# A change to a kernel

A Trainium2 kernel in Tile. Each change is traced through the code before it is run; then its result is given, and at the end why.

## The inputs

From the reference program:

~~~python
D_MODEL = 1024
BATCH = 1
SEQ = 256
DEPTH = 1
CHUNK = 64
SB_BLOCK = 128
SB_HEADS = 8
SB_HEAD_DIM = 64
SB_WIDTH = SB_HEADS * SB_HEAD_DIM
RET_HEADS = 8
RET_QK_DIM = 64
RET_V_DIM = 128
RET_QK_WIDTH = RET_HEADS * RET_QK_DIM
RET_V_WIDTH = RET_HEADS * RET_V_DIM
IN_COLS = 3 * SB_WIDTH + 2 * RET_QK_WIDTH + 2 * RET_V_WIDTH
N_BRANCHES = 2
ROPE_BASE = 10000.0
N_GROUPS = 4
EXPERTS_PER_GROUP = 4
N_EXPERTS = N_GROUPS * EXPERTS_PER_GROUP
TOP_K_IN_GROUP = 2
D_FF_EXPERT = 512
EPS = 1e-6
DEPTH_2 = 2
CTX_LEN = 256
GRID_W = 64
HEAD_DIM = 64
N_MOD = 9
D_FF = 2816
NEG_INF = -1e30
NA_HEADS = 4
NA_WIN_H_MAX = 8
NA_WIN_W = 16
NA_QCB = 16
NA_KCB = 32
NA_WIDTH = NA_HEADS * HEAD_DIM
POOL_WINDOWS = (2, 4, 8, 16)
POOL_GROUPS = 4
POOL_WIDTH = 256
POOL_GC = POOL_WIDTH // POOL_GROUPS
GQA_Q_HEADS = 8
GQA_KV_HEADS = 2
GQA_GROUP = GQA_Q_HEADS // GQA_KV_HEADS
GQA_QB = 128
GQA_Q_WIDTH = GQA_Q_HEADS * HEAD_DIM
GQA_KV_WIDTH = GQA_KV_HEADS * HEAD_DIM
ROPE_THETA = 10000.0
def setup_inputs(seed=0):
    out = dict(first_inputs(seed))
    for name, value in second_inputs(seed + 1).items():
        if name != "x":
            out[name + "_2"] = value
    return out
def setup_inputs(seed=0):
    import zlib
    import numpy as np
    out = dict(_drawn_inputs(seed))
    spreads = {}
    factors = {'b_gate': 4.472,
     'ret_norm_g': 8.0,
     'b_group_router': 8.0,
     'b_expert_router': 4.138,
     'norm_final_g': 2.752,
     'na_rpb_2': 21.489,
     'q_norm_g_2': 8.0,
     'k_norm_g_2': 8.0,
     'norm_ffn_g': 2.675}
    for name, (base, spread) in spreads.items():
        noise = np.random.default_rng([zlib.crc32(name.encode()), seed]).standard_normal(out[name].shape)
        drawn = base * np.exp(spread * noise) if base else spread * noise
        out[name] = __import__('jax').numpy.asarray(drawn.astype(out[name].dtype))
    for name, factor in factors.items():
        out[name] = (out[name] * factor).astype(out[name].dtype)
    return out
~~~

## The kernel

This version passes the check below. Parts that the changes do not touch are left out, as marked.

~~~python
from contextlib import ExitStack
import numpy as np
import concourse.bass as bass
import concourse.tile as tile
from concourse import mybir
F32 = mybir.dt.float32
F32R = mybir.dt.float32r
I32 = mybir.dt.int32
AF = mybir.ActivationFunctionType
ALU = mybir.AluOpType
AX = mybir.AxisListType
PSUM = bass.MemoryType.PSUM
D = 1024
KD = 8
S = 256
T2 = 512
# ... lines 17 to 22 stand in the diff
    "norm_ffn_g", "w_group_router", "b_group_router", "w_expert_router", "b_expert_router",
    "w_exp_gate", "w_exp_up", "w_exp_down", "norm_final_g", "c_2", "ctx_2", "c_ctx_2", "w_ada_2",
    "b_ada_2", "norm_g_2", "ffn1_up_2", "ffn1_down_2", "ffn2_up_2", "ffn2_down_2", "w_in_2",
    "w_out_2", "na_rpb_2", "pool_w_2", "pool_scale_2", "q_norm_g_2", "k_norm_g_2", "final_g_2",
]
def shape_constants():
    f4 = np.float32
# ... lines 30 to 70 left out
        same = (s_ // 64) == (t_ // 64)
# ... lines 72 to 75 left out
    pc = np.zeros((128, 2, 256), f4)
    for j in range(2):
        for m in range(128):
# ... lines 79 to 81 left out
            pc[m, j] = (1.0 / (hi - lo)).astype(f4)
    qc = 63 - p % 64
    kc = np.arange(64)
    c0 = np.clip(qc - 8, 0, 48)
    ok = (kc[None, :] >= c0[:, None]) & (kc[None, :] < c0[:, None] + 16)
# ... lines 87 to 92 left out
    before = (p[:, None] < p[None, :]).astype(f4)
# ... lines 94 to 97 left out
    c["k_pool"] = pc.reshape(128, 512)
# ... lines 99 to 104 left out
    slot = np.tile(np.arange(64, dtype=f4), (128, 1))
# ... lines 106 to 112 left out
def vec_rows(inputs):
    rows = []
    for name, n in VECS:
# ... lines 116 to 118 left out
        rows.append(a.reshape(n, 128))
    return np.ascontiguousarray(np.concatenate(rows, axis=0))
class Stop(Exception):
    pass
def body(tc, I, out, probe=None):
    with ExitStack() as ctx:
        try:
            Builder(tc, I, out, ctx, probe).run()
        except Stop:
            pass
def weave(main, side, n):
    for _ in main:
        for _ in range(n):
            if next(side, None) is None:
                break
    for _ in side:
        pass
def blend(main, side, n):
    due = 0.0
    for _ in main:
        due += n
        while due >= 1.0:
            next(side, None)
            due -= 1.0
    for _ in side:
        pass
class Builder:
    def __init__(self, tc, I, out, ctx, probe):
        self.tc, self.I, self.out, self.ctx, self.probe = tc, I, out, ctx, probe
        self.nc = tc.nc
        self.const = self.pool("const", 1)
        self.raw = self.pool("raw", 3)
# ... lines 151 to 157 stand in the diff
        return self.tc.tile_pool(name=name, bufs=bufs, reuse_waits="tile")
    def mm(self, name="mm"):
        return self.ps.tile([128, 512], F32, tag="mm", name=name, bufs=4)
    def a2(self, name="a2"):
        return self.ps.tile([128, 2, 512], F32, tag="a2", name=name, bufs=2)
    def s512(self, name="sc"):
        return self.scr.tile([128, 512], F32, tag="s", name=name)
    def small(self, shape, name, dt=F32):
        return self.scr.tile(shape, dt, tag="sm_" + name, name=name, bufs=2)
    def dump(self, name, ap):
        if self.probe and name == self.probe[0]:
            self.nc.sync.dma_start(self.probe[1], ap)
            raise Stop
    def rawtile(self):
        p = self.raw
# ... lines 173 to 179 stand in the diff
        v = self.rawtile()[:, :k * cols].rearrange("p (k c) -> p k c", c=cols)
        self.nc.sync.dma_start(v, src)
        return v
    def rows(self, w, r0, k, c0, cols):
        return self.load(w[r0:r0 + 128 * k, c0:c0 + cols].rearrange("(k p) c -> p k c", p=128), k, cols)
    def split_w(self, v):
        k, cols = v.shape[1], v.shape[2]
        r = lambda t: t[:, :k * cols].rearrange("p (k c) -> p k c", c=cols)
        wh = r(self.wsp.tile([128, 1024], F32R, tag="wh", name="wh"))
        wl = r(self.wsp.tile([128, 1024], F32R, tag="wl", name="wl"))
        self.nc.scalar.activation(wh, v, AF.Copy)
        self.nc.vector.tensor_tensor(wl, v, wh.bitcast(F32), ALU.subtract)
        return wh, wl
    def split_a(self, hi, lo, src):
        self.nc.scalar.activation(hi, src, AF.Copy)
        self.nc.vector.tensor_tensor(lo, src, hi.bitcast(F32), ALU.subtract)
    def gemm(self, o, w, act, after=lambda k: None, ks=None):
        wH, wL = w
        n = wH.shape[1]
        mm = self.nc.tensor.matmul
        for k in ks or range(n):
            aH, aL = act(k)
            mm(o, wH[:, k, :], aH, start=(k == 0), stop=False)
            mm(o, wH[:, k, :], aL, start=False, stop=False)
            mm(o, wL[:, k, :], aH, start=False, stop=(k == n - 1))
            after(k)
    def first(self, todo, vs):
        part = lambda v: slice(v * S, (v + 1) * S)
        for w, o in todo:
            self.gemm(o[:, part(vs[0])], w, self.xact(part(vs[0])), lambda k: k % 4 == 3 and self.advance())
        self.settle()
        for v in vs[1:]:
            sl = part(v)
            some = [(w, o[:, sl]) for w, o in todo if sl.stop <= o.shape[-1]]
            for k in range(4):
                for w, o in some:
                    self.gemm(o, w, self.xact(sl), ks=(k,))
            for w, o in some:
                self.gemm(o, w, self.xact(sl), ks=range(4, KD))
    def xact(self, sl):
        return lambda k: (self.xH[:, k, sl], self.xL[:, k, sl])
    def proj(self, w, r0, k, c0, ntile, act, n, cons):
        for c in range(0, ntile, 2):
            v = self.rows(w, r0, k, c0 + c * 128, 256)
            for i in range(2):
                wt = self.split_w(v[:, :, i * 128:(i + 1) * 128])
                p = self.mm("pj")[:, :n]
                self.gemm(p, wt, act)
                cons(c + i, p)
                yield True
# ... lines 230 to 260 left out
    def apply(self, v, rb, A, B, js=range(KD)):
        nc = self.nc
        sl = slice(v * S, (v + 1) * S)
        for j in js:
            t = self.s512("xt")[:, :S]
            nc.vector.scalar_tensor_tensor(t, self.h[:, j, sl], A(j), rb, ALU.mult, ALU.mult)
            hi, lo = self.xH[:, j, sl], self.xL[:, j, sl]
            if B is None:
                self.split_a(hi, lo, t)
# ... lines 270 to 272 left out
    def square(self, v, i, sq):
        nc = self.nc
        t = self.s512("sq")
        hs = self.h[:, 2 * i:2 * i + 2, v * S:(v + 1) * S]
        nc.scalar.activation(t.rearrange("p (j t) -> p j t", j=2), hs, AF.Square)
        if sq and i < 3:
            a = self.s512("sqa")
            nc.gpsimd.tensor_tensor(a, sq.pop(), t, ALU.add)
            t = a
        sq.append(t)
    def normed(self, l, n, v, sq):
        r = self.rstd(sq)
        for _ in range(3):
            yield True
        rb = self.spread(r, "rb")
        yield True
        for i in range(4):
            self.apply(v, rb, lambda j: self.amod[:, l, n, j, v:v + 1],
                       lambda j: self.mods[:, l, 3 * n * 8 + j, v:v + 1], js=(2 * i, 2 * i + 1))
            yield True
    def nps(self, name):
        return self.a2(name)[:, 0, :] if self.norm_a2 else self.mm(name)
    def advance(self, n=1):
        for _ in range(n):
            if next(self.pending, None) is None:
                break
    def settle(self):
        for _ in self.pending:
            pass
    def setup(self):
        nc, I = self.nc, self.I
# ... lines 304 to 307 left out
        self.ident, self.ones, self.tri, self.perm1, self.perm2, self.flip, self.before = (
            sqc[:, i * 128:(i + 1) * 128] for i in range(7))
        self.h = C.tile([128, KD, T2], F32, name="h")
        self.xH = C.tile([128, KD, T2], F32R, name="xH")
        self.xL = C.tile([128, KD, T2], F32R, name="xL")
# ... lines 313 to 315 left out
        for t in range(2):
            for q in range(2):
                nc.scalar.activation(self.s512("xsq"), xs[t][q], AF.Square, accum_out=ss[:, t, q:q + 1])
# ... lines 319 to 323 left out
        self.slot, self.sel, self.unit = k[:, 70:134], k[:, 134:146], k[:, 146:209]
        self.sT = C.tile([128, KD, 64], F32, name="sT")
        nc.vector.memset(self.sT, 0.0)
        self.wr = C.tile([128, KD, 20], F32, name="wr")
# ... lines 328 to 330 left out
        nc.gpsimd.tensor_tensor(self.wr, self.wr, f[:, :, None].to_broadcast([128, KD, 20]), ALU.mult)
        self.br = C.tile([128, 20], F32, name="br")
        for ap, c0, n in ((I["b_group_router"], 0, 4), (I["b_expert_router"], 4, 16)):
            nc.gpsimd.dma_start(self.br[:, c0:c0 + n],
                                bass.AP(tensor=ap.tensor, offset=ap.offset, ap=[[0, 128], [1, n]]))
        self.fin2 = C.tile([128, KD, 2], F32, name="fin2")
# ... lines 337 to 340 left out
        self.amod = C.tile([128, 2, 3, KD, 2], F32, name="amod")
        self.gmod = C.tile([128, 2, 3, KD, 2], F32, name="gmod")
    def first_norm(self, xs, ss):
# ... lines 344 to 348 left out
        dg = self.s512("xdg")
# ... lines 350 to 366 left out
    def token_tiles(self, src):
        xs = [[self.s512("xt") for q in range(2)] for t in range(2)]
# ... lines 369 to 372 left out
    def turn_tokens(self, xs, c0):
        nc = self.nc
        for t in range(2):
            for q in range(2):
# ... lines 377 to 380 left out
                nc.vector.tensor_copy(self.h[:, q * 4:q * 4 + 4, c0 + t * 128:c0 + (t + 1) * 128],
                                      p.rearrange("p (j t) -> p j t", j=4))
    def vector_rows(self):
        nc, I = self.nc, self.I
        rows = self.s512("vrows")[:, :128]
        nc.scalar.dma_start(rows, I["vec_rows"])
        brow = self.s512("brow")[:72, :256].rearrange("p (l c) -> p l c", l=2)
        nc.scalar.dma_start(brow, I["b_ada_2"].rearrange("l (r c) -> r l c", c=128))
        return rows, brow
    def vectors(self, rows, brow):
        nc, I, C = self.nc, self.I, self.const
# ... lines 392 to 397 left out
        nc.tensor.transpose(p[:, :128], rows, self.ident)
# ... lines 399 to 407 left out
    def ada(self, l, n, on_vector):
        V, mm = self.nc.vector, self.nc.tensor.matmul
        ps = self.mm("ada_ps")
# ... lines 411 to 419 left out
        for u in range(6):
# ... lines 421 to 423 left out
            for kh in range(2):
                w = self.rows(self.I["w_ada_2"][l], kh * 512, 4, c * 512, 512)
                for g in range(4):
                    k = kh * 4 + g
                    if on_vector:
# ... lines 429 to 435 left out
                        yield True
# ... lines 437 to 439 left out
                if not on_vector:
                    yield True
            if on_vector:
                late.append((acc, u))
                flush(1)
                yield True
        flush(0)
        yield True
        sb = self.s512("ada_s")
        V.tensor_copy(sb, ps)
        yield True
# ... lines 451 to 460 left out
                self.vec("ng", (l * 3 + n) * 8, 8), ALU.add, ALU.mult)
        V.tensor_scalar(self.gmod[:, l, n], self.mods[:, l, (3 * n + 2) * 8:(3 * n + 3) * 8, :],
                        1.0 if n == 1 else 0.5, None, ALU.mult)
        yield True
    def adas(self, *lns):
        for l, n in lns:
# ... lines 467 to 473 stand in the diff
        full = slice(0, N)
        half = lambda v: slice(v * S, (v + 1) * S)
        with self.sub("hid", 8) as hp, self.sub("rawf", 4) as self.raw_more, \
                self.sub("acc", 2) as self.acc:
# ... lines 478 to 483 stand in the diff
                    vb = self.rows(up, 0, KD, NFF * 128 + c0, 256)
                    todo = []
                    for i in range(2):
                        cs = slice(i * 128, (i + 1) * 128)
                        p = self.a2("pab")
                        todo.append((self.split_w(va[:, :, cs]), p[:, 0, :]))
                        todo.append((self.split_w(vb[:, :, cs]), p[:, 1, :]))
                        if pi == 0 and c == 0 and i == 0 and len(vs) == 2:
                            continue
                        if len(todo) == 4:
                            self.first(todo, vs)
                        else:
                            for w, o in todo:
                                self.gemm(o[:, full], w, self.xact(full))
                        for z in range(0, len(todo), 2):
                            pa, pb = todo[z][1][:, full], todo[z + 1][1][:, full]
                            s = self.s512("fs")[:, full]
# ... lines 501 to 508 stand in the diff
                        for _ in range(pace):
                            next(side, None)
                if pi < len(PARTS) - 1:
                    for dc in range(4):
                        v = self.rows(dn, f0 * 128, nf, dc * 256, 256)
                        for i in range(2):
                            w = self.split_w(v[:, :, i * 128:(i + 1) * 128])
                            p = self.mm("pd")
                            self.gemm(p[:, full], w, lambda f: hid[f])
                            for v2 in range(N // S):
                                self.residual(p[:, half(v2)], 2 * dc + i, l, n, v2)
                        for _ in range(pace // 2):
                            next(side, None)
                else:
                    for _ in side:
                        pass
                    ws = [self.split_w(self.rows(dn, f0 * 128, nf, dc * 256, 256)) for dc in range(4)]
                    for v in sorted(vs):
                        sq = []
                        for d in range(KD):
                            cs = slice(d % 2 * 128, d % 2 * 128 + 128)
                            w = [z[:, :, cs] for z in ws[d // 2]]
                            p = self.mm("pd")[:, :S]
                            self.gemm(p, w, lambda f: (hid[f][0][:, half(v)], hid[f][1][:, half(v)]))
                            self.residual(p, d, l, n, v)
# ... lines 534 to 537 left out
                        if after is not None:
                            self.pending = self.normed(*after, v, sq)
                        else:
                            self.sq = sq
                f0 += nf
            self.raw_more = None
    def residual(self, p, d, l, n, v):
        hs = self.h[:, d, v * S:(v + 1) * S]
        self.nc.vector.scalar_tensor_tensor(hs, p, self.gmod[:, l, n, d, v:v + 1], hs, ALU.mult, ALU.add)
# ... lines 547 to 553 left out
    def block1(self):
        nc, I = self.nc, self.I
        w_in = I["w_in"][0]
        act = self.xact(slice(0, S))
        drain = lambda g: [None for _ in g]
        def chain(*gens):
            for g in gens:
                yield from g
        with self.sub("wsp1", 4) as self.wsp, self.sub("b1", 1) as P:
            dec = P.tile([128, 8, 256], F32, name="dec")
            nc.gpsimd.dma_start(dec, I["k_dec"].rearrange("p (h c) -> p h c", h=8))
            rot = P.tile([128, 512], F32, name="rot1")
            nc.gpsimd.dma_start(rot, I["k_rot"][:, :512])
            cos, sin = rot[:, :256], rot[:, 256:]
            ysH = P.tile([128, 4, S], F32R, name="ysH")
            ysL = P.tile([128, 4, S], F32R, name="ysL")
            rv = P.tile([128, 2, 1024], F32, name="rvt")
            rq = P.tile([128, 4, S], F32, name="rq")
            rk = P.tile([128, 4, S], F32, name="rk")
            rg = self.h[:, :, S:]
            yrH, yrL = self.xH[:, :, S:], self.xL[:, :, S:]
            def vcons(dst):
                def f(t, p):
                    s = self.s512("vs")[:, :S]
# ... lines 578 to 580 left out
            def rcons(dst):
                def f(t, p):
                    s = self.s512("rs")[:, :S]
# ... lines 584 to 586 left out
                    a = self.s512("ra")[:, :S]
# ... lines 588 to 591 left out
            with self.sub("sb", 1) as Q, self.sub("sbw", 2) as W:
                sbc = Q.tile([128, 2, 384], F32, name="sbc")
# ... lines 594 to 596 left out
                q = Q.tile([128, 4, S], F32, name="sbq")
                kt = Q.tile([128, 4, S], F32, name="sbk")
                v = Q.tile([128, 2, 512], F32, name="sbv")
                cp = lambda dst, sc: (lambda t, p: nc.scalar.activation(dst[:, t, :], p, AF.Copy, scale=sc))
                drain(self.proj(w_in, 0, KD, 0, 4, act, S, cp(q, 0.125)))
                self.turn_tokens(self.xs, 0)
                drain(self.proj(w_in, 0, KD, 512, 4, act, S, cp(kt, 1.0)))
                drain(self.proj(w_in, 0, KD, 1024, 4, act, S, vcons(v)))
                hs = [slice(0, 64), slice(64, 128)]
                def sb1(hp):
                    z = self.a2("sbz")
                    for a in range(2):
                        nc.tensor.matmul(z[:, a, :256], kt[hs[a], hp, 0:128], q[hs[a], hp, :],
                                         start=True, stop=True)
                    for a in range(2):
                        nc.tensor.matmul(z[:, a, 256:384], kt[hs[a], hp, 128:256], q[hs[a], hp, 128:256],
                                         start=True, stop=True)
                    zs = W.tile([128, 2, 384], F32, name="zs")
                    nc.vector.tensor_copy(zs, z[:, :, :384])
                    l = W.tile([128, 2, 384], F32, tag="lw", name="lk")
# ... lines 617 to 619 left out
                    sp = W.tile([128, 2, 384], F32, name="sp")
# ... lines 621 to 624 left out
                def sb2(zs, sp):
# ... lines 626 to 630 left out
                    wt = W.tile([128, 2, 384], F32, tag="lw", name="wt")
# ... lines 632 to 634 left out
                def sb3(hp, wt):
                    o = self.mm("sbo")
                    vs = [slice((2 * hp + a) * 64, (2 * hp + a) * 64 + 64) for a in range(2)]
                    for a in range(2):
                        nc.tensor.matmul(o[hs[a], :256], v[:, 0, vs[a]], wt[:, a, :256], start=True, stop=False)
                    for a in range(2):
                        nc.tensor.matmul(o[hs[a], 128:256], v[:, 1, vs[a]], wt[:, a, 256:384],
                                         start=False, stop=True)
                    self.split_a(ysH[:, hp, :], ysL[:, hp, :], o[:, :256])
                def sb():
                    st1, st2 = {}, {}
                    for i in range(6):
                        if i < 4:
                            st1[i] = sb1(i)
                            yield True
                        if 0 <= i - 1 < 4:
                            st2[i - 1] = sb2(*st1.pop(i - 1))
                            yield True
                        if 0 <= i - 2 < 4:
                            sb3(i - 2, st2.pop(i - 2))
                            yield True
                main = chain(self.proj(w_in, 0, KD, 1536, 4, act, S, rcons(rq)),
                             self.proj(w_in, 0, KD, 2048, 4, act, S, rcons(rk)),
                             self.proj(w_in, 0, KD, 2560, 8, act, S, vcons(rv)),
                             self.proj(w_in, 0, KD, 3584, 8, act, S,
                                       lambda t, p: nc.vector.tensor_copy(rg[:, t, :], p)))
                nc.scalar.activation(self.sT[:, :, 30:32],
                                     self.vec("c", 0, 16).rearrange("p (v k) -> p k v", v=2), AF.Silu)
                def both():
                    side = self.ada(0, 0, False)
                    for z in main:
                        next(side, None)
                        yield z
                    for _ in side:
                        yield True
                weave(both(), sb(), 1)
            with self.sub("rt", 1) as G, self.sub("rtw", 2) as W:
                gates = G.tile([128, 16, S], F32, name="gates")
                ys = G.tile([128, 8, S], F32, name="ys")
                hs = [slice(0, 64), slice(64, 128)]
                def ret():
                    ss = self.mm("yss")
                    prev = None
                    for hp in range(5):
                        st = None
                        if hp < 4:
                            sc = self.a2("rsc")
                            for a in range(2):
                                nc.tensor.matmul(sc[:, a, :256], rk[hs[a], hp, 0:128], rq[hs[a], hp, :],
                                                 start=True, stop=True)
                            for a in range(2):
                                nc.tensor.matmul(sc[:, a, 256:384], rk[hs[a], hp, 128:256],
                                                 rq[hs[a], hp, 128:256], start=True, stop=True)
                            st = W.tile([128, 2, 384], F32, name="st")
                            dh = dec[:, 2 * hp:2 * hp + 2, :]
                            nc.vector.tensor_tensor(st[:, :, :256], sc[:, :, :256], dh, ALU.mult)
                            nc.vector.tensor_tensor(st[:, :, 256:], sc[:, :, 256:384], dh[:, :, :128], ALU.mult)
                            yield True
                        if prev is not None:
                            g = hp - 1
                            y = self.mm("ry")
                            for a in range(2):
                                vs = slice((2 * g + a) * 128, (2 * g + a + 1) * 128)
                                o = a * 256
                                nc.tensor.matmul(y[:, o:o + 256], rv[:, 0, vs], prev[:, a, :256],
                                                 start=True, stop=False)
                                nc.tensor.matmul(y[:, o + 128:o + 256], rv[:, 1, vs], prev[:, a, 256:384],
# ... lines 702 to 704 left out
                            sq = self.s512("ysq")
# ... lines 706 to 710 left out
                            yield True
# ... lines 712 to 715 left out
                    for h in range(8):
                        nc.scalar.activation(rg[:, h, :], rg[:, h, :], AF.Silu)
                    yield True
                    for hp in range(4):
                        rbp = self.spread(r[:, 4 * hp:4 * hp + 4], "yrb")
                        yv = ys[:, 2 * hp:2 * hp + 2, :]
                        nc.vector.tensor_tensor(yv, yv, rbp.rearrange("p (a t) -> p a t", a=2), ALU.mult)
                        for a in range(2):
                            h = 2 * hp + a
                            nc.vector.scalar_tensor_tensor(ys[:, h, :], ys[:, h, :], self.vec("ret", h),
                                                           rg[:, h, :], ALU.mult, ALU.mult)
                            self.split_a(yrH[:, h, :], yrL[:, h, :], ys[:, h, :])
                        yield True
                main = chain(
                    self.proj(I["w_gate"][0], 0, KD, 0, 16, act, S,
# ... lines 731 to 735 left out
                def mcons(t, p):
                    s = self.s512("ms")[:, :S]
                    nc.vector.tensor_tensor(s, p, gates[:, 8 + t, :], ALU.mult)
                    nc.vector.tensor_tensor(s, gates[:, t, :], s, ALU.add)
                    self.split_a(mH[:, t, :], mL[:, t, :], s)
                sq = []
                xs = self.token_tiles(I["ctx_2"])
                for t, _ in enumerate(self.proj(I["w_ret_out"][0], 0, KD, 0, 8,
# ... lines 744 to 748 left out
                self.pending = self.normed(0, 0, 1, sq)
                hsq = []
                lg = self.lg = self.a2("lg")[:, 0, :]
                def logits(k):
                    for t in range(2):
                        nc.tensor.matmul(lg[:, t * 20:t * 20 + 20], self.h[:, k, t * 128:(t + 1) * 128],
                                         self.wr[:, k, :], start=(k + t == 0), stop=(k + t == KD))
# ... lines 756 to 762 left out
                for _ in self.proj(I["w_out"][0], 0, KD, 0, 8, lambda k: (mH[:, k, :], mL[:, k, :]), S, hcons):
                    self.advance()
                self.settle()
                for k in range(KD - 2, KD):
# ... lines 767 to 769 left out
    def sbout(self, gates, act):
        nc = self.nc
        gv = gates.rearrange("p t s -> p (t s)")
        for i in range(4):
            nc.scalar.activation(gv[:, i * 1024:(i + 1) * 1024], gv[:, i * 1024:(i + 1) * 1024], AF.Sigmoid)
        yield from self.proj(self.I["w_sb_out"][0], 0, 4, 0, 8, act, S,
                             lambda t, p: nc.vector.tensor_tensor(gates[:, t, :], p, gates[:, t, :], ALU.mult))
# ... lines 777 to 787 stand in the diff
            nc.tensor.matmul(pp[:, 16:32], self.ones, sel[:, 0, :], start=False, stop=True)
            for t in range(2):
                nc.tensor.matmul(pp[:, 32:48], self.ones, sel[:, t, :], start=(t == 0), stop=(t == 1))
            mc = P.tile([128, 1], F32, name="mc")
            V.tensor_reduce(mc, pp[:, 32:48], AX.X, ALU.max)
            mi = P.tile([128, 1], I32, name="mi")
            V.tensor_scalar(mi, mc, -1.0, None, ALU.add)
            V.tensor_scalar(mi, mi, 6, None, ALU.logical_shift_right)
            pos = P.tile([128, 2, 16], F32, name="pos")
# ... lines 797 to 799 left out
            for t in range(2):
                for q in range(2):
                    p = self.a2("hnt")[:, 0, :] if q else self.mm("hnt")
                    for j in range(4):
                        nc.tensor.transpose(p[:, j * 128:(j + 1) * 128],
                                            self.h[:, q * 4 + j, t * 128:(t + 1) * 128], self.ident)
# ... lines 806 to 815 stand in the diff
                V.tensor_scalar(pos2, pos2, -64.0, None, ALU.add)
                for _ in self.experts(pos2, comb, hH, hL, P, W, {}):
                    pass
# ... lines 819 to 826 stand in the diff
        if c < 8:
            return self.rows(I[("w_exp_gate", "w_exp_up")[c // 4]][0, e], c // 2 % 2 * 512, 4, 0, 512)
        return self.rows(I["w_exp_down"][0, e], (c - 8) // 2 * 256, 2, 0, 1024)
    def experts(self, pos, comb, hH, hL, P, W, ready):
        nc, I = self.nc, self.I
        V = nc.vector
        mm = nc.tensor.matmul
# ... lines 834 to 836 left out
        def chunk(p, c):
            w = ready.pop((p, c), None)
            return w if w is not None else self.expert_chunk(p, c)
        def gather(n):
# ... lines 841 to 845 left out
            xg[n] = P.tile([128, KD, 256], F32, tag="xg", name="xg", bufs=2)
            for k2 in range(KD // 2):
                p = self.mm("xgp")
                for i in range(2):
                    cs = slice((2 * k2 + i) * 128, (2 * k2 + i + 1) * 128)
                    o = p[:, i * 256:(i + 1) * 256]
                    mm(o, hH[0][:, cs], gs[0], start=True, stop=False)
                    mm(o, hL[0][:, cs], gs[0], start=False, stop=False)
                    mm(o, hH[1][:, cs], gs[1], start=False, stop=False)
                    mm(o, hL[1][:, cs], gs[1], start=False, stop=True)
# ... lines 856 to 864 left out
        gs = P.tile([128, 8], F32, name="gs")
# ... lines 866 to 879 left out
        both = ((0,), (1,)) if self.raw_loop is not None else ((0, 1),)
        gather(0)
        for p in range(8):
            es = (2 * p, 2 * p + 1)
            pr = self.a2("egu")
            for m in range(2):
                for kh in range(2):
                    for aa in both:
                        w = {a: chunk(p, m * 4 + kh * 2 + a) for a in aa}
                        for kk in range(4):
                            for a in aa:
# ... lines 891 to 896 stand in the diff
                    gather(p // 2 + 1)
            s = self.s512("es")
            nc.scalar.activation(s, pr[:, 0, :], AF.Silu)
            V.scalar_tensor_tensor(s, s, gs[:, p:p + 1], pr[:, 1, :], ALU.mult, ALU.mult)
            pt = self.mm("ept")
            for f in range(4):
                nc.tensor.transpose(pt[:, f * 128:(f + 1) * 128], s[:, f * 128:(f + 1) * 128], self.ident)
            hT = W.tile([128, 4, 128], F32, name="hT", bufs=2)
            V.tensor_copy(hT, pt.rearrange("p (f s) -> p f s", f=4))
            y = self.a2("ey")
            for fh in range(2):
                for aa in both:
                    w = {a: chunk(p, 8 + fh * 2 + a) for a in aa}
                    for ff in range(2):
                        f = fh * 2 + ff
                        for n in range(2):
# ... lines 913 to 918 stand in the diff
                self.split_a(yH[:, n * 512:(n + 1) * 512], yL[:, n * 512:(n + 1) * 512], y[:, n, :])
            sqs = []
            for i in range(4):
                o = self.mm("eo")
                for dd in range(2):
                    cs = slice((2 * i + dd) * 128, (2 * i + dd + 1) * 128)
# ... lines 925 to 929 left out
                if p == 7 and self.raw_loop is None:
                    sq = self.s512("sq").rearrange("p (j t) -> p j t", j=2)
                    nc.scalar.activation(sq, hs, AF.Square)
                    sqs.append(sq)
            if sqs:
                self.sums = self.a2("sums")[:, 0, :]
                for j in range(KD):
# ... lines 937 to 939 left out
            yield p
    def two_norms(self, ss):
# ... lines 942 to 954 left out
        am = self.small([128, KD], "am")
        V.tensor_tensor(am, self.amod[:, 0, 0, :, 0], self.vec("fin1", 0, 8), ALU.mult)
        for _ in range(3):
            yield True
        rb = self.spread(r, "rb")
        yield True
        for i in range(4):
            self.apply(0, rb[:, :S], lambda j: am[:, j:j + 1], lambda j: self.mods[:, 0, j, 0:1],
                       js=(2 * i, 2 * i + 1))
            yield True
        for j in range(KD):
            hs = self.h[:, j, :S]
            V.scalar_tensor_tensor(hs, hs, self.vec("fin1", j), rb[:, S:], ALU.mult, ALU.mult)
    def route(self, lg, rs, P):
        nc = self.nc
        V = nc.vector
        A = lambda shape, name: P.tile(shape, F32, name="rt_" + name)
# ... lines 972 to 1010 left out
    def gates_of_route(self):
# ... lines 1012 to 1024 left out
        dn = A([128, 2, 1], "dn")
        V.tensor_scalar(dn, e2, 1.0, None, ALU.add)
        g1 = A([128, 2, 1], "g1")
        V.reciprocal(g1, dn)
# ... lines 1029 to 1036 left out
    def mix(self, l):
        nc, I = self.nc, self.I
        full = l == 0
        w_in = I["w_in_2"][l]
        NX = 512 if full else 256
        with self.sub("mx", 1) as P, self.sub("mxw", 2) as W:
            def width(ct):
                return 512 if (full or ct in (2, 3, 4, 5, 12, 13)) else 256
            def weights(c):
                v = self.rows(w_in, 0, KD, c * 256, 256)
                return [self.split_w(v[:, :, i * 128:(i + 1) * 128]) for i in range(2)]
            first = []
            for c in (6, 4):
                for i, w in enumerate(weights(c)):
                    first.append((2 * c + i, w, self.mm("pj")))
            rot = P.tile([128, 512], F32, name="rot2")
            nc.gpsimd.dma_start(rot, I["k_rot"][:, 512:])
            cos, sin = rot[:, :256], rot[:, 256:]
            pcn = P.tile([128, 2, 256], F32, name="pcn")
            nc.gpsimd.dma_start(pcn, I["k_pool"].rearrange("p (j t) -> p j t", j=2))
            bias = P.tile([128, 2, 4, 256], F32, name="bias")
# ... lines 1058 to 1068 left out
            pw = P.tile([128, 2, 128], F32, name="pw")
# ... lines 1070 to 1073 left out
            qa = P.tile([128, 2, 512], F32, name="qa")
            ka = P.tile([128, 2, 512], F32, name="ka")
            va = P.tile([128, 4, 256], F32, name="va")
            ub = P.tile([128, 2, 2, 272], F32, name="ub")
            nc.gpsimd.memset(ub, 0.0)
            qc = P.tile([128, 5, 512], F32, name="qc")
            k2 = P.tile([128, 2, 512], F32, name="k2")
            vc = P.tile([128, 4, 128], F32, name="vc")
            oF = P.tile([128, 4, 512], F32, name="oF")
            ss = self.a2("qss").rearrange("p a b -> p (a b)")
            g8 = P.tile([128, 1], F32, name="g8")
            nc.vector.tensor_scalar(g8, self.vec("qn", l), 0.125, None, ALU.mult)
            def cons(ct, p):
# ... lines 1087 to 1091 left out
                elif ct < 6 or ct == 13:
                    s = self.s512("vs")
# ... lines 1094 to 1099 left out
                else:
                    t = ct - 8
                    nc.vector.tensor_copy(qc[:, t, :n], p)
                    sq = self.s512("qsq")[:, :n]
# ... lines 1104 to 1108 left out
            self.norm_a2 = True
            self.first([(w, p[:, :width(ct)]) for ct, w, p in first], range(2))
            self.norm_a2 = False
            for ct, w, p in first:
                cons(ct, p[:, :width(ct)])
            def rest():
                for c in (5, 3, 0, 1, 2):
                    for i, w in enumerate(weights(c)):
# ... lines 1117 to 1119 left out
                        self.gemm(p, w, self.xact(slice(0, n)), ks=range(4))
                        yield True
                        self.gemm(p, w, self.xact(slice(0, n)), ks=range(4, KD))
                        cons(ct, p)
                        yield True
                    if c == 3:
                        pooled.extend(self.pool_sums(ub, pcn, NX))
            def side():
                yield from self.qk_norm(l, ss, qc, k2, g8, cos, sin, full, P)
                yield from self.attend(1, qc, k2, vc, None, oF, full, W)
            def w_out(k0, n, c0, cols):
                return self.split_w(self.rows(I["w_out_2"][l], k0 * 128, n, c0, cols))
            def most():
                for c in range(4):
                    v = self.rows(I["w_out_2"][l], 256, 6, c * 256, 256)
                    for i in range(2):
                        w = self.split_w(v[:, :, i * 128:(i + 1) * 128])
                        p = self.mm("po")[:, :NX]
                        act = lambda k: (self.xH[:, k + 2, :NX], self.xL[:, k + 2, :NX])
                        self.gemm(p, w, act, ks=range(3))
                        yield True
                        self.gemm(p, w, act, ks=range(3, 6))
                        for v2 in range(NX // S):
                            self.residual(p[:, v2 * S:(v2 + 1) * S], 2 * c + i, l, 1, v2)
                        yield True
            pooled = []
            main = rest()
            for _ in range(4):
                next(main)
            blend(main, side(), 2.25 if full else 1.75)
            self.pool_mix(l, pooled, pw, NX)
            for t in range(4):
                self.split_a(self.xH[:, 4 + t, :NX], self.xL[:, 4 + t, :NX], oF[:, t, :NX])
            blend(most(), self.attend(0, qa, ka, va, bias, oF, full, W), 0.75 if full else 0.5)
            ws = [w_out(0, 2, c * 512, 512) for c in range(2)]
            for v in range(NX // S):
                sl = slice(v * S, (v + 1) * S)
                sq = []
                for d in range(KD):
                    cs = slice(d % 4 * 128, d % 4 * 128 + 128)
                    p = self.mm("po")[:, :S]
                    self.gemm(p, [z[:, :, cs] for z in ws[d // 4]], self.xact(sl))
                    self.residual(p, d, l, 1, v)
# ... lines 1163 to 1166 left out
                self.pending = self.normed(l, 2, v, sq)
        self.dump(f"m_{l}", self.h)
    def qk_norm(self, l, ss, qc, k2, g8, cos, sin, full, P):
        nc = self.nc
        NX = 512 if full else 256
        sv = ss[:, :40].rearrange("p (t c a) -> p t c a", t=5, a=2)
        v = P.tile([128, 5, 4, 2], F32, name="qv")
        if not full:
# ... lines 1175 to 1180 left out
        for _ in range(3):
            yield True
# ... lines 1183 to 1193 left out
        def turn(t):
            pp = self.mm("qpp")[:, :256]
            nc.tensor.matmul(pp, self.perm2, qc[:, t, :256], start=True, stop=True)
            a_ = self.s512("qra")[:, :256]
# ... lines 1198 to 1217 left out
    def attend(self, kind, q, k, v, bias, oF, full, W):
        nc = self.nc
        mm = nc.tensor.matmul
# ... lines 1221 to 1225 left out
        def scores(hp, qt):
# ... lines 1227 to 1252 left out
            for i in range(n):
                a, j = divmod(i, m)
                sl = slice(j * nk, (j + 1) * nk)
# ... lines 1256 to 1295 left out
        for hp in range(nh // 2):
# ... lines 1297 to 1337 left out
            nc.vector.tensor_scalar(z, p, self.vec("ps", l * 2 + j), None, ALU.mult)
# ... lines 1339 to 1354 left out
    def run(self):
        I = self.I
# ... lines 1357 to 1359 left out
        self.wsp = self.pool("wsp", 4, reuse_waits="tile")
# ... lines 1361 to 1385 left out
    I = {}
    for name, a in arrays.items():
        I[name] = nc.dram_tensor(name, a.shape, mybir.dt.from_np(a.dtype), kind="ExternalInput").ap()
# ... lines 1389 to 1393 left out
~~~

## The check

Each version is built for the chip and then run in the instruction-level simulator with its race detector on. The run must end, and the outputs must be finite and agree with the reference within bounds. A version can fail by a data race, a semaphore race, a deadlock, NaN or inf, wrong values, a read of memory that it has not written, or a refusal by the build. The simulator fills memory that was never written with NaN and refuses most reads of bytes that still belong to an earlier tile. Tile gives a tile its slot at its first write; tiles of one tag take their slots in the order in which the code first writes them, while other ready work may be reordered; a deadlock over slots is found when the kernel is built. The race detector takes semaphore waits and drains, with what follows from them, as order. Queue order serves between TensorE's matmuls and transposes, except in the row-tile case below; on another engine it does not order a compute instruction's write after an earlier compute instruction's read, whatever the distance. It also counts as data races, when nothing orders them, two engines on one PSUM bank and 32-partition quadrant, reads included; two matmuls from different row tiles of one tiling mode into one bank and quadrant; and two Pool instructions in which different Q7 cores both read or both write the same 16 partitions, the cores being counted from each operand's start partition. A wait on an engine's compute instruction covers its earlier compute instructions. Most reads of SBUF or PSUM bytes last written under another tensor's name are refused, padding included.

## Change 1, to the kernel above

~~~diff
--- before.py
+++ after.py
@@ -17,6 +17,7 @@
 EPS = 1e-6
 NFF = 22
 PARTS = (6, 6, 6, 4)
+EARLY = 1
 NEG = -1e30
 _INS = [
     "x", "norm_mix_g", "w_in", "w_gate", "b_gate", "w_sb_out", "w_ret_out", "ret_norm_g", "w_out",
@@ -151,7 +152,7 @@
         self.scr = self.pool("scr", 7)
         self.ps = self.pool("ps", 1, space=PSUM)
         self.raw_more, self.raw_loop, self.raw_n = None, None, 0
-        self.pending, self.norm_a2 = iter(()), False
+        self.pending, self.early, self.norm_a2 = iter(()), iter(()), False
     def pool(self, name, bufs, **k):
         return self.ctx.enter_context(self.tc.tile_pool(name=name, bufs=bufs, **k))
     def sub(self, name, bufs):
@@ -173,7 +174,7 @@
         if self.raw_loop is not None:
             p = self.raw_loop
         elif self.raw_more is not None:
-            p = self.raw if self.raw_n % 7 < 3 else self.raw_more
+            p = self.raw if self.raw_n % self.raws < 3 else self.raw_more
             self.raw_n += 1
         return p.tile([128, 2048], F32, tag="raw", name="raw")
     def load(self, src, k, cols):
@@ -467,7 +468,7 @@
             yield from self.ada(l, n, True)
     def ffn(self, l, n, up, dn, vs, side, pace, after):
         nc = self.nc
-        self.raw_n = 0
+        self.raw_n, self.raws = 0, 7
         if len(vs) == 1:
             self.settle()
         N = 256 * len(vs)
@@ -478,6 +479,8 @@
             f0 = 0
             for pi, nf in enumerate(PARTS):
                 hid = []
+                N = 256 if l + n == 0 and pi == EARLY else 256 * len(vs)
+                full = slice(0, N)
                 for c in range(nf // 2):
                     c0 = (f0 + 2 * c) * 128
                     va = self.rows(up, 0, KD, c0, 256)
@@ -501,8 +504,8 @@
                             nc.scalar.activation(s, pa, AF.Silu)
                             t = self.s512("ft")[:, full]
                             nc.vector.tensor_tensor(t, s, pb, ALU.mult)
-                            hH = hp.tile([128, N], F32R, tag="hH", name="hH")
-                            hL = hp.tile([128, N], F32R, tag="hL", name="hL")
+                            hH, hL = (hp.tile([128, 256 * len(vs)], F32R, tag=x, name=x)[:, full]
+                                      for x in ("hH", "hL"))
                             self.split_a(hH, hL, t)
                             hid.append((hH, hL))
                         todo = []
@@ -777,11 +780,16 @@
     def moe(self):
         nc, I = self.nc, self.I
         V = nc.vector
-        with self.sub("moe", 1) as P, self.sub("moew", 1) as W, self.sub("rawm", 4) as self.raw_more:
-            hH = [P.tile([128, 1024], F32R, name=f"hnH{t}") for t in range(2)]
-            hL = [P.tile([128, 1024], F32R, name=f"hnL{t}") for t in range(2)]
+        self.raw_n, self.raws = 0, 6
+        with self.sub("wspe", 2) as self.wsp, self.sub("hide", PARTS[EARLY]) as E, self.sub("hn", 1) as Q, \
+                self.sub("moe", 1) as P, self.sub("moew", 1) as W, self.sub("rawm", 3) as self.raw_more:
+            hH = [Q.tile([128, 1024], F32R, name=f"hnH{t}") for t in range(2)]
+            hL = [Q.tile([128, 1024], F32R, name=f"hnL{t}") for t in range(2)]
             rs = self.rs
+            self.early = self.early_ffn(E)
+            self.fill(3)
             comb, sel = self.route(self.lg, rs, P)
+            self.fill(3)
             pp = self.mm("pos")
             nc.tensor.matmul(pp[:, 0:16], self.before, sel[:, 0, :], start=True, stop=True)
             nc.tensor.matmul(pp[:, 16:32], self.before, sel[:, 1, :], start=True, stop=False)
@@ -806,10 +814,11 @@
                     hi, lo = hH[t][:, q * 512:(q + 1) * 512], hL[t][:, q * 512:(q + 1) * 512]
                     nc.scalar.activation(hi, p, AF.Copy, scale=rs[:, t:t + 1])
                     V.scalar_tensor_tensor(lo, p, rs[:, t:t + 1], hi.bitcast(F32), ALU.mult, ALU.subtract)
+            self.fill(2)
             self.gates_of_route()
             more = nc.values_load(mi[0:1, 0:1], min_val=0, max_val=3)
             order = [(p, c) for p in range(8) for c in range(12)]
-            ready = {pc: self.expert_chunk(*pc) for pc in order[:7]}
+            ready = {pc: self.expert_chunk(*pc) for pc in order[:4]}
             pos2 = P.tile([128, 2, 16], F32, name="pos2")
             V.tensor_copy(pos2, pos)
             with self.sub("rawo", 1) as self.raw_loop, self.tc.For_i(0, more, 1):
@@ -819,8 +828,45 @@
             self.raw_loop = None
             for _ in self.experts(pos, comb, hH, hL, P, W, ready):
                 pass
+            for _ in self.early:
+                pass
             self.raw_more = None
         self.pending = self.two_norms(self.sums)
+    def fill(self, n):
+        for _ in range(n):
+            next(self.early, None)
+    def early_ffn(self, E):
+        nc, I = self.nc, self.I
+        up, dn = I["ffn1_up_2"][0], I["ffn1_down_2"][0]
+        f0, nf = sum(PARTS[:EARLY]), PARTS[EARLY]
+        sl = slice(S, 2 * S)
+        hid = []
+        def fetch(c):
+            c0 = (f0 + 2 * c) * 128
+            return [self.rows(up, 0, KD, m + c0, 256) for m in (0, NFF * 128)]
+        nxt = fetch(0)
+        for c in range(nf // 2):
+            cur, nxt = nxt, fetch(c + 1) if 2 * c + 2 < nf else None
+            for i in range(2):
+                p = self.mm("pab")
+                for m in range(2):
+                    w = self.split_w(cur[m][:, :, i * 128:(i + 1) * 128])
+                    for ks in (range(4), range(4, KD)):
+                        self.gemm(p[:, m * S:(m + 1) * S], w, self.xact(sl), ks=ks)
+                        yield True
+                s, t = self.s512("fs")[:, :S], self.s512("ft")[:, :S]
+                nc.scalar.activation(s, p[:, :S], AF.Silu)
+                nc.vector.tensor_tensor(t, s, p[:, S:], ALU.mult)
+                hid.append([E.tile([128, S], F32R, tag=x, name=x) for x in ("eH", "eL")])
+                self.split_a(*hid[-1], t)
+        for dc in range(4):
+            v = self.rows(dn, f0 * 128, nf, dc * 256, 256)
+            for i in range(2):
+                w = self.split_w(v[:, :, i * 128:(i + 1) * 128])
+                p = self.mm("pd")[:, :S]
+                self.gemm(p, w, lambda f: hid[f])
+                self.residual(p, 2 * dc + i, 0, 0, 1)
+                yield True
     def expert_chunk(self, p, c):
         I = self.I
         e = 2 * p + c % 2
@@ -891,6 +937,8 @@
                                 mm(pr[a * 64:a * 64 + 64, m, :],
                                    xg[p // 2][:, kh * 4 + kk, es[a] % 4 * 64:es[a] % 4 * 64 + 64], w[a][:, kk, :],
                                    start=(kh == 0 and kk == 0), stop=(kh == 1 and kk == 3))
+                    if self.raw_loop is None:
+                        self.fill(1)
             if p % 2 == 0:
                 slot_gates(p // 2)
                 if p < 6:
@@ -913,6 +961,8 @@
                             for a in aa:
                                 mm(y[a * 64:a * 64 + 64, n, :], hT[:, f, a * 64:a * 64 + 64],
                                    w[a][:, ff, n * 512:(n + 1) * 512], start=(f == 0), stop=(f == 3))
+                if self.raw_loop is None:
+                    self.fill(1)
             yH = W.tile([128, 1024], F32R, name="yH")
             yL = W.tile([128, 1024], F32R, name="yL")
             for n in range(2):
~~~

### Trace

1. Hunks in order.
- `EARLY = 1`: part 1, `f0 = 6`, `nf = 6`.
- `self.early` starts as an empty iterator.
- `rawtile`: the modulus becomes `self.raws`; pools `raw` (3 slots) and `raw_more`.
- `ffn` sets `raws = 7`.
- `ffn`: `N = 256` for `l = n = 0`, `pi = 1`.
- `hH`, `hL` are allocated at full width and sliced by `full`.
- `moe`: `raws = 6`; new pools `wspe` (2), `hide` (6), `hn` (1); `rawm` goes from 4 to 3; two `fill(3)`.
- `fill(2)`; `ready` holds 4 chunks instead of 7.
- Drain of `self.early`; new `early_ffn` with tags `raw`, `wh`, `wl`, `mm`, `s`, `eH`, `eL`; it reads `xH/xL[:, k, 256:512]` and updates `h[:, d, 256:512]`.
- Two `fill(1)` in `experts`, guarded by `raw_loop is None`.

2. Is every feature counted once? `early_ffn` reads up columns 768, 1024, 1280 (256 wide, plus the copy at 2816) and down rows 768 to 1535. It adds through `residual(p, 2 * dc + i, 0, 0, 1)`. In `ffn(0, 0)`, `pi = 1` has `full = slice(0, 256)` and `range(N // S)` gives only `v2 = 0`. At `pi = 2`, `N` returns to 512. The last part uses `half(v)` on 512-wide tiles. Context half plus latent half cover part 1 exactly once.

3. Who writes what is read early? `self.pending = self.normed(0, 0, 1, sq)` in `block1` writes `xH/xL[:, j, 256:512]`, and `self.settle()` finishes it there. `gmod[:, 0, 0]` comes from `self.ada(0, 0, False)`, drained in `both()`. The early residual changes `h`, not `xH`, so the later parts see the same normalised input. The printed `moe` lines touch `h` only at columns below 256; lines 834 to 879 are partly left out.

4. PSUM flags. Tile `pab` is one bank. For `m = 0`, `start=(k == 0)` fires once, in `range(4)`, and `stop` at `k = 7`. The Trainium skill, PSUM — Partial Sum Buffer, states that a first matmul clears the written-bits of the whole bank, on the quadrants it writes, but not the data, so a second group started in the same bank and quadrants would corrupt an open one. Here `m = 1` starts only after `m = 0` has issued all 24 matmuls, and matmuls complete in order. Work interleaved at the yields writes other tiles, hence other banks.

5. State at `For_i`. Each `i` yields 4 times; 3 + 3 + 2 = 8 yields stop after the last gemm of `c = 0, i = 1`. Both groups are closed, and the Silu has not been traced. One `mm` slot of 4 stays held over the loop. The printed loop users `xgp`, `ept`, `eo` are each consumed before or independently of the next, so 3 slots serve. `slot_gates` is left out. No `fill` runs in the loop: both are guarded.

6. Raw slots before the loop (n % 6 < 3 goes to `raw`). `fetch(0)`: n0, n1 in `raw`. `fetch(1)`: n2 in `raw`, n3 in `rawm`. `ready`: n4, n5 in `rawm`, n6, n7 in `raw`. n6 and n7 need the slots of n0 and n1. Their last readers are the four `split_w` calls of `c = 0`, all traced within the 8 yields. Held at the loop: n2, n6, n7 and n3, n4, n5, which is 3 and 3. The loop draws from `rawo`. This fits exactly.

7. Raw slots after the loop, fills numbered F1 onward, 6 per `p`. F1 follows `m = 0, kh = 0` and runs `fetch(2)`: n8 in `raw`, n9 in `rawm`. n8 needs a slot; n6 is freed by the `kh = 1` matmuls, which do not depend on n8. n9 takes the slot of n4. Next, chunks 4 and 5 are n10 and n11, both in `rawm`, where n3 and n9 are held: one slot is free for a pair whose matmuls interleave over `a`. Is this a cycle?

8. n3 is `cur[1]` of `c = 1`, read by `split_w` at F3 and F7. The F7 split needs a `wh` and a `wl` slot out of 2. Write order is F1, F3, F5, F7. F5 takes the F1 slot, freed by the gemms of F1 and F2. F7 takes the F3 slot, freed by the gemms of F3 and F4. Those write the `pab` tile first written at F1 and read only `xH`, `xL` and the split `wh`, `wl` tiles. `split_w` uses no `mm` or `s` tile. None of this depends on n11, and ready work may be reordered, so n3 is released and n11 loads. The pair n12, n13 in `raw` (n2, n8 held) resolves the same way through the F5 split of n2. The cycle does not close; it costs a stall.

9. Middle and last trips. From then until F13 and F15 only n8 and n9 are held, leaving 2 slots per pool, enough for (14, 15), (16, 17), (18, 19). `c = 2` fetches nothing, since `2 * 2 + 2 < 6` is false. F17 to F24 each pair holds one down tile of 6 × 256 = 1536 ≤ 2048 columns; its split is 768 ≤ 1024 columns. The generator ends at F25, the first fill of `p = 4`, and the final drain is empty. `hid` holds 6 tiles per tag in 6 slots.

10. Operands and neighbours. Silu reads PSUM on ScalarE; `tensor_tensor(t, s, p[:, S:])` has one PSUM input. ScalarE and VectorE both read the `pab` bank, but the multiply reads `s`, so it waits for the Silu. Each `residual` reads and writes `h` in one VectorE instruction, and the next access to those bytes is a tracked dependency. `self.wsp` is set to `wspe` by the `with`; `run` assigns the pool `wsp` at line 1360, and whether that follows `moe` lies in lines left out.

11. Space in `moe`, per partition. Added: `wspe` 2 × 2 × 4 = 16 KiB, `hide` 12 KiB; removed: 8 KiB; net +20 KiB. Printed: `h`, `xH`, `xL` 48, `raw` 24, `s` 14, `rawm` 24, `rawo` 8, `hn` 16, `xg` 16, `yH/yL` 8, `hT` 4, new 28, in all 190 KiB, plus about 7 KiB of visible constants. The Trainium skill, SBUF — State Buffer, gives about 208 KiB usable. The gather and routing tiles are left out, so the total cannot be formed; about 11 KiB remain for them. In `ffn` the tag sizes are unchanged.

12. Weighing. No fault is certain on the printed lines. The possible ones, in the order they would be met: no SBUF space (step 11), then a slot deadlock at build (steps 5 and 7). The riskiest new access is the load of n11 into `rawm`; it is closed by `w = self.split_w(cur[m][:, :, i * 128:(i + 1) * 128])`, which frees n3 without depending on n11. The version is expected to pass.

Verdict before the run: it passes the check (chance of passing: 64 in 100).

### Result

The version deadlocked.

~~~text
DeadlockException: Deadlock detected!
Tile raw_4701 (needed by I-4702, InstDMACopy from kernel.py::182) is waiting for a slot of tag 'raw' (without tag= or offset=, a tile's tag is its name) of pool 'rawm' (bufs=3); all of that tag's slots are held by raw_3197, raw_3442, raw_3444.
Tile raw_4699 (needed by I-4700, InstDMACopy from kernel.py::182) is waiting for a slot of tag 'raw' (without tag= or offset=, a tile's tag is its name) of pool 'raw' (bufs=3); all of that tag's slots are held by raw_3195, raw_3446, raw_3448.
Tile wh_4887 (needed by I-4889, InstActivation from kernel.py::191) is waiting for a slot of tag 'wh' (without tag= or offset=, a tile's tag is its name) of pool 'wspe' (bufs=2); all of that tag's slots are held by wh_4704, wh_4752.
Tile xgp_3472 (needed by I-3455, BassTileLoopBlock from kernel.py::824) is waiting for a slot of tag 'mm' of pool 'ps' (bufs=4); only 1 of that tag's slots is held (by pab_3306), but this control-flow block can't start until as many are free as its body uses.
If the tiles on a line above must be live at the same time, raise bufs= for their tag or give some of them another tag.
  line 1440, in kernel: with tile.TileContext(nc) as tc:
~~~

## Trying a fix

The `xgp_3472` line holds the fault: the loop block cannot start until as many `mm` slots are free as its body uses, and `pab_3306` holds one of 4. In `early_ffn` the eight fills before `For_i` end at the fourth `yield True` of `c = 0, i = 1`. Its gemms are traced, but the Silu and multiply that read `pab` come in the next fill, behind the loop. The loop waits for the tile, and its readers wait for the loop. Step 5 counted 3 slots as enough. The waits for `raw_4699`, `raw_4701` and `wh_4887` follow, since the chunks that hold slots are read behind the loop. The repair here traces those readers before the fourth pause; a larger `bufs` would need another PSUM bank, and `mm` and `a2` already take all 8, while one more fill would open a new `pab`.

~~~diff
--- before.py
+++ after.py
@@ -854,5 +854,6 @@
                     for ks in (range(4), range(4, KD)):
                         self.gemm(p[:, m * S:(m + 1) * S], w, self.xact(sl), ks=ks)
-                        yield True
+                        if m == 0 or ks.start == 0:
+                            yield True
                 s, t = self.s512("fs")[:, :S], self.s512("ft")[:, :S]
                 nc.scalar.activation(s, p[:, :S], AF.Silu)
@@ -860,4 +861,5 @@
                 hid.append([E.tile([128, S], F32R, tag=x, name=x) for x in ("eH", "eL")])
                 self.split_a(*hid[-1], t)
+                yield True
         for dc in range(4):
             v = self.rows(dn, f0 * 128, nf, dc * 256, 256)
~~~

Each `i` still yields four times, so the eight fills now end after `split_a`; no early `mm` or `s` tile is open at `For_i`, and all four `mm` slots can come free. Fill numbers and raw order stay as they were. The remaining risk is a second deadlock behind the loop, where n11 needs n3 released by the F7 split; that split needs only the gemms of F3 and F4. Left-out lines and races at run time also weigh. Chance of passing: 77 in 100.

The patched version passed the check.

The run confirms that moving the fourth pause behind `split_a` cures the deadlock; the patched version was not run on a chip. Neither hunk was tested alone. The patch adds no wait and gives up no part of the change. One reading was loose to the point of error: `wh_4887` does not wait because "the chunks that hold slots are read behind the loop". Its slots are held by early splits whose gemms likewise lie behind it.

## Why change 1 failed

By the message, a control-flow block waits until as many slots are free as its body uses. The readers of `pab` could not move ahead of the loop by reordering: tiles of one tag are first written in code order, `fs` has tag `s` and comes after the loop's `es`, and the multiply reads `fs`. Before the change, the printed lines suspended no generator there with an `mm` tile open.

On a chip. The build stops while the instructions are being ordered, so no program exists and nothing reaches a chip.

The trace in hindsight. Step 5 found the deciding fact, "One `mm` slot of 4 stays held over the loop", and then dismissed it: "so 3 slots serve". It assumed that the loop body takes `mm` slots one at a time, as straight-line code does, and did not ask what a `For_i` block needs in order to start. The printed code showed four `xgp` tiles per `gather`, plus `ept` and `eo`, against `bufs=4`.

Step 12 therefore named the wrong riskiest access, the load of n11. The count of step 6 agrees with the message, three holders in each pool. The patched version keeps the same fetch order and pools, so the suspicions of steps 7 and 11 were not faults, and step 8 was right to clear the first.

To carry over. When a change suspends a generator before a `For_i` block, count the yields to the exact stopping line and list the tiles whose last reader is traced after the loop and cannot be moved ahead of it. For each such tag, check whether the loop body uses at least `bufs` tiles of it, as it does of `mm` here: the block then does not start while a tile that the body does not use, like `pab_3306`, holds a slot.
